# A change to a kernel

A Trainium2 kernel in raw Bass. Each change is traced through the code before it is run; then its result is given, and at the end why.

## The inputs

From the reference program:

~~~python
D_MODEL = 1024
BATCH = 1
SEQ = 1024
DEPTH = 1
DEC_BATCH = 8
DEC_SEQ = 8
PAST_LEN = 1024
PAGE_SIZE = 128
N_HEADS = 8
QK_NOPE = 64
QK_ROPE = 32
V_HEAD = 64
Q_RANK = 384
KV_RANK = 256
MLA_WIDTH = N_HEADS * V_HEAD
QK_SCALE = (QK_NOPE + QK_ROPE) ** -0.5
ROPE_BASE = 10000.0
Q_BLOCK = 128
N_GROUPS = 8
GROUP_DIM = 64
GMLP_WIDTH = N_GROUPS * GROUP_DIM
CHUNK = 128
OFF_KV = Q_RANK
OFF_KR = OFF_KV + KV_RANK
OFF_G = OFF_KR + QK_ROPE
IN_COLS = OFF_G + 2 * GMLP_WIDTH
MIX_WIDTH = MLA_WIDTH + GMLP_WIDTH
D_FF = -(-8 * D_MODEL // (3 * 256)) * 256
EPS = 1e-6
kernel_name = "hymba_mla_gmlp_decoder_step"
_drawn_inputs = setup_inputs
def setup_inputs(seed: int = 0) -> dict:
    key = jax.random.key(seed)
    ks = iter(jax.random.split(key, 32))
    f32 = jnp.float32
    def nrm(shape, scale):
        return jax.random.normal(next(ks), shape, f32) * scale
    def gain(shape):
        return 1.0 + 0.05 * jax.random.normal(next(ks), shape, f32)
    n_pages = PAST_LEN // PAGE_SIZE
    n_used = DEC_BATCH * n_pages
    n_pool = n_used + (n_used + 3) // 4
    page_table = jax.random.permutation(next(ks), n_pool)[:n_used].reshape(DEC_BATCH, n_pages).astype(jnp.int32)
    return {
        "x_prompt": nrm((BATCH, SEQ, D_MODEL), 1.0),
        "x_sample": nrm((DEC_BATCH, DEC_SEQ, D_MODEL), 1.0),
        "cache_ckv": nrm((DEPTH, n_pool, PAGE_SIZE, KV_RANK), 1.0),
        "cache_krope": nrm((DEPTH, n_pool, PAGE_SIZE, QK_ROPE), 1.0),
        "page_table": page_table,
        "norm1_g": gain((DEPTH, D_MODEL)),
        "w_in": nrm((DEPTH, D_MODEL, IN_COLS), D_MODEL ** -0.5),
        "q_norm_g": gain((DEPTH, Q_RANK)),
        "w_q_up": nrm((DEPTH, Q_RANK, N_HEADS * (QK_NOPE + QK_ROPE)), Q_RANK ** -0.5),
        "kv_norm_g": gain((DEPTH, KV_RANK)),
        "w_uk": nrm((DEPTH, KV_RANK, N_HEADS, QK_NOPE), KV_RANK ** -0.5),
        "w_uv": nrm((DEPTH, KV_RANK, N_HEADS, V_HEAD), KV_RANK ** -0.5),
        "v_norm_g": gain((DEPTH, GMLP_WIDTH)),
        "v_norm_b": nrm((DEPTH, GMLP_WIDTH), 0.02),
        "w_spatial": nrm((DEPTH, N_GROUPS, CHUNK, CHUNK), CHUNK ** -0.5),
        "b_spatial": 1.0 + nrm((DEPTH, N_GROUPS, CHUNK), 0.1),
        "out_norm_mla_g": gain((DEPTH, MLA_WIDTH)),
        "out_norm_gmlp_g": gain((DEPTH, GMLP_WIDTH)),
        "w_out": nrm((DEPTH, MIX_WIDTH, D_MODEL), MIX_WIDTH ** -0.5),
        "norm2_g": gain((DEPTH, D_MODEL)),
        "w_gate": nrm((DEPTH, D_MODEL, D_FF), D_MODEL ** -0.5),
        "w_up": nrm((DEPTH, D_MODEL, D_FF), D_MODEL ** -0.5),
        "w_down": nrm((DEPTH, D_FF, D_MODEL), D_FF ** -0.5),
        "final_norm_g": gain((D_MODEL,)),
    }
def setup_inputs(seed=0):
    import zlib
    import numpy as np
    out = dict(_drawn_inputs(seed))
    spreads = {}
    factors = {'v_norm_b': 2.873}
    for name, (base, spread) in spreads.items():
        noise = np.random.default_rng([zlib.crc32(name.encode()), seed]).standard_normal(out[name].shape)
        drawn = base * np.exp(spread * noise) if base else spread * noise
        out[name] = __import__('jax').numpy.asarray(drawn.astype(out[name].dtype))
    for name, factor in factors.items():
        out[name] = (out[name] * factor).astype(out[name].dtype)
    return out
~~~

## The kernel

This version passes the check below. Parts that the changes do not touch are left out, as marked.

~~~python
from contextlib import ExitStack
import concourse.bass as bass
from concourse import mybir
F32 = mybir.dt.float32
F32R = mybir.dt.float32r
I32 = mybir.dt.int32
ALU = mybir.AluOpType
ACT = mybir.ActivationFunctionType
AX = mybir.AxisListType
P = 128
D = 1024
SEQ = 1024
NB, TS = 8, 8
NS = NB * TS
T = SEQ + NS
KD = D // P
H = 8
NOPE, ROPE, VH = 64, 32, 64
QK = NOPE + ROPE
QR, KVR = 384, 256
KQ, KC = QR // P, KVR // P
G, GD = 8, 64
GW = G * GD
KG = GW // P
FF = 2816
NF = FF // P
PAGES, PAGE, POOL = 8, 128, 80
EPS = 1e-6
SCALE = QK ** -0.5
CH = [(0, 384), (384, 384), (768, 320)]
NC = len(CH)
CH1 = [(0, 128), (128, 256), (384, 384), (768, 320)]
J_N2 = 0
J_N3 = J_N2 + 2 * NC
J_N4 = J_N3 + NC
J_N5 = J_N4 + NC
NT = 9
XT = 10
XT_AT = [*range(0, SEQ, P), T - P, SEQ]
XT_BATCH = (0, 1, 3, 6, XT)
PAIRS = H // 2
UNITS = 4 * PAIRS
REC = 2 * KVR + ROPE
BLOCKS = P // ROPE
CB = 6
DUOS = NB // 2
NEW = PAGES * PAGE
GEN = 2 * NC + 2
AMONG = range(1, 1 + 2 * KC)
N_V, N_SP, N_U, N_IN = 0, 4, 5, 9
N_HEAD = N_IN + KQ + KC + 1
N_OUT = N_HEAD + 2 * PAIRS
N_FF = N_OUT + 2 * KD
MIXED = [*range(KG, 2 * KG), *range(KG)]
U_SPLITS = (2, 3, 4, 4)
U_LAG = 4
TURNS = NF // 2
HALF, SUB = T // 2, T // 4
KH = KD // 2
ROWS_OUT = [*range(KH, KD), *range(KH)]
OUT_STEPS = [(i, 2 * (i // KD) + c) for i in range(2 * KD - 2) for c in range(2)]
OUT_STEPS += [(i, c) for c in (2, 3) for i in (2 * KD - 2, 2 * KD - 1)]
ADDED_1, ADDED_2 = KD - 2, 2 * KD - 5
# ... lines 64 to 69 stand in the diff
B_TERMS = {M2: ((0, 1),), M6: ((0, 1), (1, 1)), M4: ((2, 1), (0, -1)), M1: ((0, 1), (3, 1)),
           M3: ((1, 1), (3, -1)), M5: ((3, 1),), M7: ((2, 1), (3, 1))}
TARGETS = {M2: ((2, 1), (3, -1)), M6: ((3, 1),), M4: ((0, 1), (2, 1)), M1: ((0, 1), (3, 1)),
           M3: ((1, 1), (3, 1)), M5: ((1, 1), (0, -1)), M7: ((0, 1),)}
STEPS = (PROD + 1) * TURNS
RING = 4
SLOTS = (0, 2, 3, 1)
LAST, LATE = STEPS - 2 * TURNS, STEPS - TURNS
A_MADE = (M2, M6, M1, M7, M5)
LOADS = {p: 3 if p == M3 else 0 if p == M7 else len(A_TERMS[p]) for p in range(PROD)}
PASSES = PROD + 1
COLUMNS = ((HALF, HALF), (0, SUB), (SUB, SUB))
def mixed_order(c):
    return MIXED if c < 3 else range(2 * KG)
def rows(t):
    return P if t < NT - 1 else NS
def xt_rows(b):
    return min(P, T - XT_AT[b])
def xt_of(t):
    return t if t < NT - 1 else XT - 1
def raw_count(n):
    return 16 * (n // 2 + (n < 2))
def offsets(n):
    return [*range(0, n - P + 1, P)] + ([n - P] if n % P else [])
def tr_count(u):
    return 12 * (u // 2) + 4 * (u % 2)
def gen_order(p):
    return range(GEN) if p else (*range(2, GEN), 0, 1)
def gen_place(p, i):
    return GEN * p + gen_order(p).index(i) + 1
def gen_bank(p, i):
    return i % 4 if p else (7, 3, 2, 7, 3, 0, 1, 2)[i]
def gens_at(u, kt):
    return range(2 * kt, 2 * kt + 2) if u % 4 == 3 and u + 1 < UNITS and kt < 4 else ()
def row_at(u, kt):
    qi = kt - (4 if u % 4 == 3 else 0)
    return qi if u + 1 < UNITS and 0 <= qi < 4 else None
def row_late(u, kt):
    return u % 4 == 3 and kt == 4
def prob_at(qt):
    return P * (qt * (qt + 1) // 2)
def build(nc, d):
    ctx = ExitStack()
    with ctx:
        class Region:
            def __init__(self, start, end=None):
                self.start, self.here, self.end = start, start, end
            def put(self, name, shape, dt=F32):
                n = 4
                for s in shape[1:]:
                    n *= s
                t = nc.alloc_sbuf_tensor_at(name, shape, dt, offset=self.here)
                self.here += (n + 31) // 32 * 32
                assert self.end is None or self.here <= self.end, name
                return t
        small = Region((nc.sbuf_base + 63) // 64 * 64)
        ident = small.put("ident", [P, P])
        ones = small.put("ones", [P, P])
        picked = small.put("picked", [P, 3, P])
        g1, gq, gkv = small.put("g1", [P, KD]), small.put("gq", [P, KQ]), small.put("gkv", [P, KC])
        g_mla, g_gmlp = small.put("g_mla", [P, KG]), small.put("g_gmlp", [P, KG])
        g2, gf = small.put("g2", [P, KD]), small.put("gf", [P, KD])
        bs, bs8 = small.put("bs", [P, G]), small.put("bs8", [NS, G])
        pages = small.put("pages", [1, NB * PAGES], I32)
        mhalf = small.put("mhalf", [P, 1])
        stat6, mv = small.put("stat6", [P, 2, 6]), small.put("mv", [P, 2, 2])
        sums = small.put("sums", [P, 3])
        ms, rt = small.put("ms", [P, 4, 3]), small.put("rt", [P, 4, 3])
        ve, rv, ssq = (small.put(n, [P, 4]) for n in ("ve", "rv", "ssq"))
        nmx, sm, rsm = (small.put(n, [P, 4]) for n in ("nmx", "sm", "rsm"))
        warm = small.put("warm", [P, 1])
# ... lines 141 to 159 left out
        xt = Region(X0, nc.sbuf_usable_end).put("xt", [P, 3, D])
# ... lines 161 to 260 left out
        sqy = reg.put("sqy", [P, KH, HALF])
        aHL[4:4] = [Region(B0 + 3 * 16 * HALF * 2 + 4096 * r).put(f"aHL{7 + r}", [P, 2, 512], F32R) for r in range(RING)]
        sqt = Region(V0 + 16384).put("sqt", [P, 2, KH, SUB])
        reg = Region(V0, V0 + 8192)
        rs5 = reg.put("rs5", [P, HALF])
        ms5, rt5 = reg.put("ms5", [P, 3, 5]), reg.put("rt5", [P, 3, 5])
        ps = ctx.enter_context(nc.psum_tensor("ps", [P, 8, 512], F32))
# ... lines 268 to 281 left out
        nm_sq, nm_sum, nm_pick, nm_mean, nm_pow, nm_spread = (
            sem("nm_" + n) for n in ("sq", "sum", "pick", "mean", "pow", "spread"))
# ... lines 284 to 317 left out
        dn, dn_ev, y_add, y_last = (sem(n) for n in ("dn", "dn_ev", "y_add", "y_last"))
        n5_sq, n5_add, n5_t, n5_x = sem("n5_sq"), sem("n5_add"), sem("n5_t"), sem("n5_x")
# ... lines 320 to 386 left out
        def _(sp_):
# ... lines 388 to 448 left out
            def fetch(b, numbers):
                for j, page in enumerate(numbers):
# ... lines 451 to 561 left out
            def load_down(t):
# ... lines 563 to 565 left out
                for x, (a, _) in enumerate(A_TERMS[p]):
# ... lines 567 to 594 left out
            for h, (c0, n) in enumerate(COLUMNS):
# ... lines 596 to 603 left out
        def _(pool):
            def split(n, hi, lo, width=1024):
# ... lines 606 to 610 left out
                pool.tensor_scalar(hi, r, 1.0, 0.0, ALU.mult, ALU.add).then_inc(split_hi, 1)
# ... lines 612 to 614 left out
            def fold(j, sq, k, n, done):
# ... lines 616 to 618 left out
                pool.tensor_tensor(sq[:, 0:k, 0:n], sq[:, 0:k, 0:n], sq[:, k:2 * k, 0:n], ALU.add).then_inc(sq_fold, 1)
# ... lines 620 to 628 left out
            def add_squares(i):
# ... lines 630 to 632 left out
                pool.tensor_tensor(sqa[:, :], sqa[:, :], sqb[:, i % 2, :], ALU.add).then_inc(n4_added, 1)
            pool.memset(ones[:, :], 1.0).then_inc(made, 1)
# ... lines 635 to 653 left out
            for t in range(NT + 1):
# ... lines 655 to 661 left out
                for j, at in enumerate(U_SPLITS):
# ... lines 663 to 705 left out
            def query_lo(p):
                for hh in range(2):
                    for c, (c0, n) in enumerate(CH):
# ... lines 709 to 713 left out
            def normalise(u):
                for qi in range(3):
# ... lines 716 to 719 left out
                    pool.tensor_tensor(row, row, rsm[:, r % 4:r % 4 + 1].broadcast_to((P, n)),
                                       ALU.mult).then_inc(s_pn, 1)
# ... lines 722 to 766 left out
            def add_quarter(c):
# ... lines 768 to 770 left out
                pool.tensor_tensor(sqa[:, cols], sqa[:, cols], sqb[:, 0, cols], ALU.add).then_inc(n4_added, 1)
# ... lines 772 to 791 left out
            for h in range(len(COLUMNS)):
                k = len(offsets(COLUMNS[h][1]))
                pool.wait_ge(nm_mean, J_N5 + h + 1)
                pool.tensor_tensor(rt5[:, h, 0:k], ms5[:, h, 0:k], mhalf[:, :].broadcast_to((P, k)),
                                   ALU.pow).then_inc(nm_pow, 1)
        @block.tensor
        def _(pe):
# ... lines 799 to 802 left out
            def sum_squares(j, bank, sq, k, n):
                pe.wait_ge(nm_sq, j + 1)
                for kk in range(k):
                    last = nc.tensor.matmul(ps[:, bank, 0:n], ones[:, :], sq[:, kk, 0:n], start=kk == 0,
# ... lines 807 to 810 left out
            def spread(j, bank, n):
                pe.wait_ge(nm_pow, j + 1)
                for i, o in enumerate(offsets(n)):
# ... lines 814 to 816 left out
            def keep_busy(bank, times):
                for _ in range(times):
                    nc.tensor.matmul(ps[:, bank, 0:P], ones[:, :], ones[:, :], start=True, stop=True)
# ... lines 820 to 888 left out
            for m in range(KQ + KC + 1):
                pe.wait_ge(split_lo, N_IN + m + 1)
                s = m % 2
                for c, (c0, n) in enumerate(CH):
# ... lines 893 to 1157 left out
            def row_sum(bank, sources, i, o):
                for x, src in enumerate(sources):
                    last = nc.tensor.matmul(ps[:, bank, 500 + i:501 + i], src[:, o:o + P], ones[:, 0:1],
                                            start=x == 0, stop=x == len(sources) - 1)
                return last
            def row_sums(g, bank, sources, at):
                for i, o in enumerate(at):
                    last = row_sum(bank, sources, i, o)
                last.then_inc(nm_sum, 1)
            half_at = [SUB * x + o for x in range(2) for o in offsets(SUB)]
            for q, (i, c) in enumerate(OUT_STEPS):
# ... lines 1169 to 1180 left out
                for j, k in enumerate(mixed_order(c)):
# ... lines 1182 to 1194 left out
                if q == 2 * KD + 3:
                    pe.wait_ge(nm_pow, J_N4 + 1)
                    for x in range(2):
                        for j, o in enumerate(offsets(SUB)):
# ... lines 1199 to 1202 left out
                elif q == len(OUT_STEPS) - 2:
                    pe.wait_ge(n4_sq, 2 * KD)
                    pe.wait_ge(n4_added, ADDED_2 + 1)
                    row_sums(1, 6, (sqa[:, :], sqb[:, 1, :]), offsets(SUB))
            spread(J_N4 + 1, 6, SUB)
            def first_turn():
                for j in range(PROD):
# ... lines 1210 to 1216 left out
                    for g, part_s in order:
# ... lines 1218 to 1246 left out
                        if j == 0 and (g, s) == (0, 0):
                            pe.wait_ge(n4_sq, 2 * KD + 2)
                            pe.wait_ge(n4_added, ADDED_2 + 2)
                            row_sums(2, 7, (sqa[:, :], sqb[:, 1, :]), [SUB + o for o in offsets(SUB)])
# ... lines 1251 to 1258 left out
                        if j == 0:
                            pe.wait_ge(added, SUMS * i + (g - 3))
                        elif j == 1:
                            pe.wait_ge(added, SUMS * i + (g - 1))
                        elif j == 3:
                            pe.wait_ge(kept, 2 * i + (g + 1))
                        else:
                            pe.wait_ge(added, SUMS * i + {2: (1, 2), 4: (3, 4), 5: (5, 6), 6: (8, 10)}[j][g])
                        for s in range(2):
                            cols = slice(SUB * s, SUB * s + SUB)
                            for k in range(KH):
                                at = slice(512 * g + P * k, 512 * g + P * k + P)
                                last = mm3(ps[:, b + s, 0:SUB], w[:, 0, at], w[:, 1, at], xH[j][:, k, cols],
                                           xL[j][:, k, cols], k == 0, k == KH - 1)
                        last.then_inc(prod, 1)
            first_turn()
            with pe.Fori(0, (TURNS - 3) // 2) as i:
                for r in range(2):
                    turn(2 * i + (1 + r), 1 - r)
            turn(TURNS - 2, 1)
            turn(TURNS - 1, 0)
            def token_sums(h, sources, bank, n, gap):
                for x, src in enumerate(sources):
                    for i, o in enumerate(offsets(n)):
                        last = nc.tensor.matmul(ps[:, bank + gap * i, 500 + i:501 + i], src[:, o:o + P], ones[:, 0:1],
                                                start=x == 0, stop=x == len(sources) - 1)
                last.then_inc(nm_sum, 1)
            def token_spread(h, banks):
                pe.wait_ge(nm_pow, J_N5 + h + 1)
                n = COLUMNS[h][1]
                for x, b in enumerate(banks):
                    for c in range(0, SUB, P):
                        a, z = SUB * x + c, min(SUB * x + c + P, SUB * x + SUB)
                        while a < z:
                            i = next(i for i, o in enumerate(offsets(n)) if o <= a < o + P)
                            o = offsets(n)[i]
                            e = min(z, o + P)
                            last = nc.tensor.matmul(ps[:, b, a - SUB * x:e - SUB * x],
                                                    repeated(rt5[:, h, i:i + 1]), ident[:, a - o:e - o],
                                                    start=True, stop=True)
                            a = e
                last.then_inc(nm_spread, 1)
            for t in range(STEPS):
                p, k = t // TURNS, t % TURNS
                if t == LAST + 7:
                    pe.wait_ge(n5_add, 4)
                    pe.wait_ge(dn_ev, KH * M7)
                    token_sums(0, [sqh[:, 0, :]], 1, HALF, 0)
                elif t == LAST + 10:
                    token_spread(0, (5, 7))
                elif t == LATE + 5:
                    pe.wait_ge(n5_add, 9)
                    token_sums(1, [sqt[:, 0, 0, :]], 0, SUB, 0)
                elif t == LATE + 8:
                    token_spread(1, (2,))
                pe.wait_ge(dn_lo, lows(t))
                w, x = weights_of(t), bHL[t % RING]
                for o in range(KH):
                    if p == M7 + 1 and k == 0:
                        pe.wait_ge(nm_mean, J_N5 + 1)
                        if o >= 2:
                            pe.wait_ge(rs_x, 3)
                    elif k == 0 and p:
                        pe.wait_ge(dn_ev, KH * (p - 1) + o + 1)
                    elif k == 0:
                        pe.wait_ge(added, SUMS * TURNS + o - 3)
                    at = slice(P * o, P * o + P)
                    for s in range(2) if p < M7 else (p - M7,):
                        cols = slice(SUB * s, SUB * s + SUB) if p < M7 else slice(0, SUB)
                        last = mm3(ps[:, 2 * o + s, 0:SUB], w[:, 0, at], w[:, 1, at], x[:, 0, cols], x[:, 1, cols],
                                   k == 0, k == TURNS - 1)
# ... lines 1330 to 1344 stand in the diff
        @block.scalar
        def _(act):
            def hi(out, x, scale=1.0):
                return nc.scalar.activation(out, x, ACT.Copy, scale=scale)
            def load_table(function):
                act.wait_ge(made, 4)
                nc.scalar.activation(warm[:, :], ones[:, 0:1], function)
            def squares(j, out, x):
                nc.scalar.activation(out, x, ACT.Square).then_inc(nm_sq, 1)
            def square_rows(b):
                m = xt_rows(b)
                act.wait_ge(ld_xt[b % 3], 16 * (b // 3 + 1 + (b % 3 < 2)))
                nc.scalar.activation(xt[0:m, b % 3, :], xt[0:m, b % 3, :], ACT.Square,
                                     accum_out=ssq1[0:m, b:b + 1]).then_inc(n1_sq, 1)
            def hi1(c):
                c0, n = CH1[c]
                act.wait_ge(ld_x[c], 16)
                for k in range(KD):
                    hi(hH[:, k, c0:c0 + n], x1[:, k, c0:c0 + n], g1[:, k:k + 1]).then_inc(n1_hi, 1)
            act.wait_ge(ld_g1, 16)
            hi1(0)
            hi1(1)
            load_table(ACT.Gelu)
            hi1(2)
            for b in range(3):
                square_rows(b)
            for t in range(NT + 1):
                if t == 2:
                    hi1(3)
                elif t == 3:
                    for b in range(3, 6):
                        square_rows(b)
                elif t == 5:
                    for b in range(6, XT):
                        square_rows(b)
                    act.wait_ge(ld_const, CONST)
                    hi(cmaskR[:, :], cmask[:, :]).then_inc(made_r, 1)
                    hi(identR[:, :], ident[:, :]).then_inc(made_r, 1)
                if t < NT:
                    m = rows(t)
                    act.wait_ge(v_ready, t + 1)
                    act.wait_ge(n1_pow, sum(at <= xt_of(t) for at in XT_BATCH))
                    nc.scalar.activation(v_tile(t), ps[0:m, t % 4, :], ACT.Gelu,
                                         scale=rv1[0:m, xt_of(t):xt_of(t) + 1]).then_inc(v_gelu, 1)
                if t >= 2:
                    act.wait_ge(v_fin, t - 1)
                    hi(vH[:, t - 2, :], v_tile(t - 2)).then_inc(v_hi, 1)
            act.wait_ge(v_lo, NT - 1)
            for t in range(NT + U_LAG):
                if t < NT:
                    m = rows(t)
                    act.wait_ge(u_ready, t + 1)
                    if t >= 2:
                        act.wait_ge(u_sq, t - 1)
                    nc.scalar.activation(ut[0:m, t % 2, :], ps[0:m, (t + 1) % 4, :], ACT.Gelu,
                                         scale=rv1[0:m, xt_of(t):xt_of(t) + 1]).then_inc(u_gelu, 1)
                if 1 <= t <= NT:
                    w = t - 1
                    m, s = rows(w), w % 4
                    act.wait_ge(u_g, w + 1)
                    nc.scalar.activation(ut[0:m, w % 2, :], mix[0:m, w, :], ACT.Square,
                                         accum_out=ssq[0:m, s:s + 1]).then_inc(u_sq, 1)
                if t >= U_LAG:
                    w = t - U_LAG
                    m = rows(w)
                    act.wait_ge(u_tr, w + 1)
                    hi(gT[:, :, P * w:P * w + m],
                       ps[:, 5 + w % 2, :].rearrange("p (k n) -> p k n", k=KG)[:, :, 0:m]).then_inc(u_out, 1)
            def move(q):
                c0, n = CH[q % NC]
                m = q // NC
# ... lines 1416 to 1764 left out
            for t in range(2, STEPS):
# ... lines 1766 to 1770 left out
                if t == LAST + 1:
# ... lines 1772 to 1774 left out
                    square(sqy[:, :, :], slice(KH, KD), slice(0, HALF), n5_sq)
# ... lines 1776 to 1784 left out
                elif t == LATE + 4:
                    act.wait_ge(y_last, KH)
                    square(sqt[:, 0, :, :], slice(0, KH), slice(0, SUB), n5_sq)
            for o in range(KH):
                act.wait_ge(y_last, KH + o + 1)
                square(sqt[:, 1, o, :], o, slice(SUB, HALF), n5_t)
        @block.vector
        def _(dve):
            def scaled(out, x, gain, factor):
                return nc.vector.scalar_tensor_tensor(out, x, gain, factor, ALU.mult, ALU.mult)
            def columns(j, bank, width, n, eps=None):
                full, k = n // P, len(offsets(n))
# ... lines 1797 to 1799 left out
                last = nc.vector.tensor_tensor(picked[:, 0:full, :],
                                               ps[:, bank, 0:full * P].rearrange("p (i n) -> p i n", n=P),
                                               ident[:, :].unsqueeze(1).broadcast_to((P, full, P)), ALU.mult)
                if k > full:
                    last = nc.vector.tensor_tensor(picked[:, full, :], ps[:, bank, n - P:n], ident[:, :],
                                                   ALU.mult)
                last.then_inc(nm_pick, 1)
                dve.wait_ge(nm_pick, 2 * j + 1)
                nc.vector.tensor_reduce(sums[:, 0:k], picked[:, 0:k, :], AX.X, ALU.add).then_inc(nm_pick, 1)
                dve.wait_ge(nm_pick, 2 * j + 2)
                if eps is None:
                    nc.vector.tensor_scalar(ms[:, j % 4, 0:k], sums[:, 0:k], 1.0 / width, EPS,
                                            ALU.mult, ALU.add).then_inc(nm_mean, 1)
                else:
                    nc.vector.scalar_tensor_tensor(ms[:, j % 4, 0:k], sums[:, 0:k], 1.0 / width, eps,
                                                   ALU.mult, ALU.add).then_inc(nm_mean, 1)
# ... lines 1816 to 1820 left out
            def low1(c, ks=range(KD)):
                c0, n = CH1[c]
                for k in ks:
                    dve.wait_ge(n1_hi, KD * c + k + 1)
                    nc.vector.scalar_tensor_tensor(hL[:, k, c0:c0 + n], x1[:, k, c0:c0 + n], g1[:, k:k + 1],
                                                   hH[:, k, c0:c0 + n], ALU.mult, ALU.subtract).then_inc(n1_lo, 1)
            def mean1(b):
                cols = slice(XT_BATCH[b], XT_BATCH[b + 1])
                dve.wait_ge(n1_sq, cols.stop)
                nc.vector.tensor_scalar(q1[:, cols], ssq1[:, cols], 1.0 / D, EPS, ALU.mult, ALU.add).then_inc(n1_mean, 1)
# ... lines 1831 to 1838 left out
            for t in range(NT + 1):
# ... lines 1840 to 1843 left out
                elif t == 5:
                    mean1(3)
                    dve.wait_ge(n1_mean, len(XT_BATCH) - 1)
                    nc.vector.tensor_scalar(eq1[:, :], q1[:, 0:3 * NC], EPS, None, ALU.mult).then_inc(n1_mean, 1)
                if t < NT:
# ... lines 1849 to 1854 left out
                    nc.vector.tensor_scalar(ve[0:m, t % 4:t % 4 + 1], mv[0:m, s, 1:2], EPS, None,
                                            ALU.add).then_inc(v_ve, 1)
                if t >= 1:
# ... lines 1858 to 1860 left out
                    nc.vector.tensor_scalar(x, x, mv[0:m, w % 2, 0:1], rv[0:m, w % 4:w % 4 + 1], ALU.subtract,
                                            ALU.mult).then_inc(v_nd, 1)
                    dve.wait_ge(v_nd, 2 * w + 1)
                    nc.vector.tensor_tensor(x, x, vgb[0:m, 0, :], ALU.mult).then_inc(v_nd, 1)
                    dve.wait_ge(v_nd, 2 * w + 2)
                    nc.vector.tensor_tensor(x, x, vgb[0:m, 1, :], ALU.add).then_inc(v_fin, 1)
                for j, at in enumerate(U_SPLITS):
                    if t == at:
                        weights_lo(N_U + j, gw(uwL, j), gw(uwH, j))
            for g in range(G):
                dve.wait_ge(sp_ready, g + 1)
                nc.vector.tensor_scalar(mix[:, 0:8, GD * g:GD * g + GD],
                                        ps[:, 4 + g % 4, :].rearrange("p (c n) -> p c n", c=8),
                                        bs[:, g:g + 1], None, ALU.add).then_inc(sp_free, 1)
            dve.wait_ge(sp_ready, G + 1)
            grp = "p (g n) -> p g n"
            nc.vector.tensor_tensor(mix[0:NS, 8, :].rearrange(grp, g=G), ps[0:NS, 4, :].rearrange(grp, g=G),
                                    bs8[:, :].unsqueeze(2).broadcast_to((NS, G, GD)), ALU.add).then_inc(sp_free, 1)
            dve.wait_ge(sp_free, G + 1)
            for t in range(NT + 1):
                if t < NT:
                    m = rows(t)
                    dve.wait_ge(u_gelu, t + 1)
                    nc.vector.tensor_tensor(mix[0:m, t, :], ut[0:m, t % 2, :], mix[0:m, t, :],
                                            ALU.mult).then_inc(u_g, 1)
                if t >= 1:
# ... lines 1887 to 1889 left out
                    nc.vector.tensor_scalar(ve[0:m, s], ssq[0:m, s], 1.0 / GW, EPS, ALU.mult,
                                            ALU.add).then_inc(v_ve, 1)
                    dve.wait_ge(v_rv, NT + w + 1)
                    nc.vector.tensor_scalar(mix[0:m, w, :], mix[0:m, w, :], rv[0:m, s], None,
                                            ALU.mult).then_inc(u_gn, 1)
# ... lines 1895 to 1897 left out
            def fold_squares2(j):
# ... lines 1899 to 1901 left out
                if j < NC:
                    nc.vector.tensor_tensor(sq[:, 0, :], sq[:, 0, :], sq[:, 2, :], ALU.add).then_inc(n2_fold, 1)
                    dve.wait_ge(n2_fold, 2 * j + 1)
                nc.vector.tensor_tensor(sq[:, 0, :], sq[:, 0, :], sq[:, 1, :], ALU.add).then_inc(n2_fold, 1)
# ... lines 1906 to 1919 left out
            nc.vector.tensor_tensor(csr[NOPE:P, :], csr[NOPE:P, :], cs[NOPE:P, :], ALU.mult).then_inc(kr_a, 1)
# ... lines 1921 to 1934 left out
            def rope_key(c):
# ... lines 1936 to 1938 left out
                nc.vector.tensor_tensor(kr[NOPE:QK, cols], ps[NOPE:QK, b, 0:n], csr[NOPE:QK, cols],
                                        ALU.mult).then_inc(kr_a, 1)
                if c:
                    dve.wait_ge(kr_ok, c)
                nc.vector.tensor_tensor(qr2[NOPE:QK, 0:n], ps[QK:P, b, 0:n], csr[QK:P, cols],
                                        ALU.mult).then_inc(kr_a, 1)
                dve.wait_ge(kr_a, 2 * c + 3)
                nc.vector.tensor_tensor(kr[NOPE:QK, cols], kr[NOPE:QK, cols], qr2[NOPE:QK, 0:n],
                                        ALU.add).then_inc(kr_ok, 1)
            dve.wait_ge(kr_a, 1)
            dve.wait_ge(z_ready, NC * (KQ + KC + 1))
            def move_gen(p, i):
                dve.wait_ge(gen_ready, gen_place(p, i))
                b = gen_bank(p, i)
                if i >= 2:
# ... lines 1954 to 1960 left out
                    nc.vector.scalar_tensor_tensor(qt_[NOPE:P, j % 3, 0:n], ps[NOPE:P, b, 0:n], SCALE,
                                                   cs[NOPE:P, cols], ALU.mult, ALU.mult).then_inc(gen_free, 1)
# ... lines 1963 to 1976 left out
            def invert(r):
# ... lines 1978 to 1985 left out
                if qi == 3:
# ... lines 1987 to 1989 left out
                    nc.vector.tensor_scalar(row, row, rsm[:, s], None, ALU.mult).then_inc(s_pd, 1)
# ... lines 1991 to 2024 left out
            nc.vector.tensor_tensor(rep[NOPE:P, :].rearrange("p (j n) -> p j n", j=BLOCKS),
                                    ident[NOPE:P, NOPE:QK].unsqueeze(1).broadcast_to((P - NOPE, BLOCKS, ROPE)),
                                    ident[NOPE:P, QK:P].unsqueeze(1).broadcast_to((P - NOPE, BLOCKS, ROPE)),
                                    ALU.add).then_inc(made_r, 1)
# ... lines 2029 to 2048 left out
            def sample_max(g):
# ... lines 2050 to 2052 left out
                nc.vector.tensor_tensor(new, new, smask[:, g, :], ALU.add).then_inc(sp_masked, 1)
# ... lines 2054 to 2079 left out
            def scale_heads(c, bank):
# ... lines 2081 to 2083 left out
                nc.vector.tensor_tensor(x, x, ps[:, bank, 0:n].unsqueeze(1).broadcast_to((P, KG, n)),
                                        ALU.mult).then_inc(n3_x, 1)
# ... lines 2086 to 2105 left out
            def mixed_low(c, js):
                cols = slice(SUB * c, SUB * c + SUB)
                for j in js:
# ... lines 2109 to 2111 left out
                    nc.vector.scalar_tensor_tensor(mL[:, k, cols], x[:, k % KG, cols], gain[:, k % KG:k % KG + 1],
                                                   mH[:, k, cols], ALU.mult, ALU.subtract).then_inc(m_lo, 1)
            def add_rows(q):
# ... lines 2115 to 2121 left out
                nc.vector.tensor_tensor(x, x, ps[:, q % 4, 0:SUB], ALU.add).then_inc(w_free, 1)
# ... lines 2123 to 2135 left out
            def weight_sums(i):
# ... lines 2137 to 2141 left out
                nc.vector.tensor_tensor(s2[:, 0, :], a[:, 2, :], a[:, 3, :], ALU.add).then_inc(s_add, 1)
# ... lines 2143 to 2151 left out
            def row_means(g, bank, out):
                dve.wait_ge(nm_sum, J_N4 + g + 1)
                k = out.shape[1]
                nc.vector.tensor_scalar(out, ps[:, bank, 500:500 + k], 1.0 / D, EPS,
                                        ALU.mult, ALU.add).then_inc(nm_mean, 1)
# ... lines 2157 to 2175 left out
            def add_squares(i):
                dve.wait_ge(n4_sq, i + 1)
                dve.wait_ge(n4_added, ADDED_1 + i - KD - 1)
                nc.vector.tensor_tensor(sqa[:, :], sqa[:, :], sqb[:, i % 2, :], ALU.add).then_inc(n4_added, 1)
# ... lines 2180 to 2231 left out
            def summed(i, out, x, g, b, count, sums):
                dve.wait_ge(prod, 2 * PROD * i + count)
                dve.wait_ge(added, SUMS * i + sums)
                nc.vector.tensor_tensor(halves(out[:, g, :]), halves(x[:, g, :]), pair(b + 2 * g),
                                        ALU.add).then_inc(added, 1)
            def block11(i, g):
                dve.wait_ge(kept, 2 * i + (g + 1))
                if isinstance(i, int) and i == 0:
                    dve.wait_ge(prod, 3 + g)
                    nc.vector.tensor_tensor(halves(bufC[:, g, :]), halves(bufP[:, g, :]), pair(4 + 2 * g),
                                            ALU.add).then_inc(added, 1)
# ... lines 2243 to 2270 left out
            def times(i, buf, gates, sums):
                dve.wait_ge(gated, 4 * i + gates)
                dve.wait_ge(added, SUMS * i + sums)
                nc.vector.tensor_tensor(buf[:, 1, :], buf[:, 0, :], buf[:, 1, :], ALU.mult).then_inc(blocks, 1)
# ... lines 2275 to 2323 left out
                times(i, bufC, 1, 2)
                for g in range(2):
                    u2(i, g)
                for g in range(2):
                    u3(i, g)
                for g in range(2):
                    block22_u4(i, g)
                times(i, bufD, 2, 10)
                if last:
                    down_sum(0)
                    down_sum(1)
                    down_low(0)
                for g in range(2):
                    block21(i, g)
                times(i, bufC, 3, 12)
                for g in range(2):
                    block12(i, g)
                if last:
                    down_low(1)
                times(i, bufP, 4, 14)
            def down_sum(t):
                p, k = t // TURNS, t % TURNS
                if p < M7 and len(A_TERMS[p]) == 2:
                    dve.wait_ge(ff_full[SLOTS[t % RING]], raw_loads(t))
                    x = araw[:, SLOTS[t % RING], :, :]
                    nc.vector.tensor_tensor(x[:, 0, :], x[:, 0, :], x[:, 1, :],
                                            ALU.add if A_TERMS[p][1][1] > 0 else ALU.subtract).then_inc(a_sum, 1)
                elif p == M3:
                    dve.wait_ge(ff_full[SLOTS[t % RING]], raw_loads(t))
                    nc.vector.tensor_tensor(a7[:, k, :], a7[:, k, :], araw[:, SLOTS[t % RING], 1, :],
                                            ALU.subtract).then_inc(a_sum, 1)
            def act_sum(t):
                p, k = t // TURNS, t % TURNS
                terms = () if p >= M7 else B_TERMS[p]
                if p == M5:
                    nc.vector.tensor_tensor(b7[:, k, :], ab[2][:, k, :], ab[3][:, k, :], ALU.add).then_inc(b_sum, 1)
                elif len(terms) == 2:
                    if (before := b_sum_before(t)) is not None:
                        dve.wait_ge(dn_lo, 2 * before + 2)
                    for b, _ in terms:
                        wait_act(dve, b, k)
                    nc.vector.tensor_tensor(bsum[:, b_sum_slot(t), :], ab[terms[0][0]][:, k, :],
                                            ab[terms[1][0]][:, k, :],
                                            ALU.add if terms[1][1] > 0 else ALU.subtract).then_inc(b_sum, 1)
            def down_low(t):
                if t < LATE:
                    dve.wait_ge(dn_hi, highs(t, 0))
                    w = weights_of(t)
                    nc.vector.tensor_tensor(w[:, 1, :], w_down(t), w[:, 0, :], ALU.subtract).then_inc(dn_lo, 1)
                dve.wait_ge(dn_hi, highs(t, 1))
                x = bHL[t % RING][:, :, 0:SUB if t >= LAST else HALF]
                nc.vector.tensor_tensor(x[:, 1, :], act_of(t), x[:, 0, :], ALU.subtract).then_inc(dn_lo, 1)
            def add_part(p, x):
                b, sign = TARGETS[p][x // 2]
                r = slice(2 * (x % 2), 2 * (x % 2) + 2)
                dve.wait_ge(dn_ev, KH * p + r.stop)
                for j in range(2):
                    dve.wait_ge(ld_x[2 * (b // 2) + j], 64)
                if adds_to(p) + x:
                    dve.wait_ge(y_add, adds_to(p) + x)
                nc.vector.tensor_tensor(y_block(b)[:, r, :], y_block(b)[:, r, :], part[:, r, :],
                                        ALU.add if sign > 0 else ALU.subtract).then_inc(y_add, 1)
            with dve.Fori(0, (TURNS - 3) // 2) as i:
                for r in range(2):
                    turn(2 * i + (1 + r))
            turn(TURNS - 2)
            turn(TURNS - 1, last=True)
            def fold(x, rows, ready):
                dve.wait_ge(n5_sq, ready)
                nc.vector.tensor_tensor(x[:, 0:rows, :], x[:, 0:rows, :], x[:, rows:2 * rows, :],
                                        ALU.add).then_inc(n5_add, 1)
# ... lines 2395 to 2401 stand in the diff
                if h:
                    dve.wait_ge(nm_spread, J_N5 + h + 1)
                else:
                    dve.wait_ge(rs_x, 3)
                c0, n = COLUMNS[h]
                x = x2[:, k, c0:c0 + n]
                scaled(x, x, gf[:, k:k + 1], ps[:, 2 if h == 1 else 7, 0:n] if h else rs5[:, :]).then_inc(n5_x, 1)
            def add_last(s, o):
                dve.wait_ge(dn, sums_done(M7 + s, o))
                dve.wait_ge(y_add, adds_to(M7))
                x = x2[:, o, SUB * s:SUB * s + SUB]
                nc.vector.tensor_tensor(x, x, ps[:, 2 * o + s, 0:SUB], ALU.add).then_inc(y_last, 1)
            for t in range(2, STEPS):
                down_sum(t)
                act_sum(t)
                if t >= 3:
                    down_low(t - 1)
                if TURNS <= t < LATE and t % TURNS in range(RING - 1, RING - 1 + 2 * len(TARGETS[t // TURNS - 1])):
                    add_part(t // TURNS - 1, t % TURNS - RING + 1)
                if t == LAST + 5:
                    fold(sqh[:, KH:KD, :], 2, 2)
                elif t == LAST + 6:
                    fold(sqh[:, 0:KH, :], 2, 3)
                elif t == LAST + 7:
                    dve.wait_ge(n5_add, 2)
                    nc.vector.tensor_tensor(sqh[:, 0:2, :], sqh[:, 0:2, :], sqh[:, KH:KH + 2, :],
                                            ALU.add).then_inc(n5_add, 1)
                    dve.wait_ge(n5_add, 3)
                    fold(sqh, 1, 3)
                elif t == LATE:
                    token_means(0)
                elif t == LATE + 1:
                    fold(sqy, 2, 1)
                    dve.wait_ge(n5_add, 5)
                    fold(sqy, 1, 1)
                elif t == LATE + 3:
                    for o in range(KH):
                        add_last(0, o)
                    for k in range(2):
                        scale_y(0, k)
                elif t == LATE + 5:
                    fold(sqt[:, 0, :, :], 2, 4)
                    dve.wait_ge(n5_add, 7)
                    fold(sqt[:, 0, :, :], 1, 4)
                    dve.wait_ge(n5_add, 8)
                    nc.vector.tensor_tensor(sqt[:, 0, 0, :], sqt[:, 0, 0, :], sqy[:, 0, 0:SUB],
                                            ALU.add).then_inc(n5_add, 1)
                elif t in (LATE + 4, LATE + 6, LATE + 7):
                    k = 2 * (t - LATE - 4) + 2 if t == LATE + 4 else 2 * (t - LATE - 4)
                    for k in range(k, k + 2):
                        scale_y(0, k)
                elif t == LATE + 9:
                    token_means(1)
            down_low(STEPS - 1)
            for k in range(KD):
                scale_y(1, k)
            for o in range(KH):
                add_last(1, o)
            def gain_y(k):
                x = x2[:, k, SUB:HALF]
                if k < KH:
                    dve.wait_ge(n5_t, k + 1)
                nc.vector.tensor_scalar(x, x, gf[:, k:k + 1], None, ALU.mult).then_inc(n5_gain, 1)
            def factor_y(k):
                dve.wait_ge(n5_gain, KD)
                dve.wait_ge(nm_spread, J_N5 + 3)
# ... lines 2468 to 2476 stand in the diff
                factor_y(k)
def _by_tile(v, k):
    return v.reshape(k, P).T
def _pieces(w, k, step=P):
    m = w.shape[1] // step
    return w.reshape(k, P, m, step).transpose(2, 1, 0, 3).reshape(m, P, k * step)
def kernel(**inputs):
    import numpy as np
    import concourse.bacc as bacc
    from concourse.bass_utils import run_bass_kernel_spmd
    a = {k: np.asarray(v) for k, v in inputs.items()}
    f = np.float32
    x = np.concatenate([a["x_prompt"].reshape(SEQ, D), a["x_sample"].reshape(NS, D)])
    arr = {"x": x.T.reshape(KD, P, T).transpose(1, 0, 2), "x_tok": x}
    w_in = a["w_in"][0]
    o_kr = QR + KVR
    o_u = o_kr + ROPE
    o_v = o_u + GW
    half = ROPE // 2
    arr["w_v"] = w_in[:, o_v:].reshape(4, 2, P, GW).transpose(0, 2, 1, 3).reshape(4, P, 1024)
    arr["w_u"] = w_in[:, o_u:o_v].reshape(4, 2, P, GW).transpose(0, 2, 1, 3).reshape(4, P, 1024)
    k_rope = w_in[:, o_kr:o_u]
    k_tile = np.concatenate([np.zeros((D, NOPE), f), k_rope, k_rope[:, half:], k_rope[:, :half]], 1)
    arr["w_in"] = _pieces(np.concatenate([w_in[:, :o_kr], k_tile], 1), KD)
    arr["w_sp"] = a["w_spatial"][0].transpose(2, 0, 1).reshape(P, G * P)
    wbd = np.zeros((NB, TS, G, NB, TS), f)
    for b in range(NB):
        wbd[b, :, :, b, :] = a["w_spatial"][0][:, :TS, :TS].transpose(2, 0, 1)
    arr["wbd"] = wbd.reshape(NS, G, NS)
    arr["bs"] = a["b_spatial"][0].T
    arr["bs8"] = np.tile(a["b_spatial"][0][:, :TS].T, (NB, 1))
    arr["vgb"] = np.broadcast_to(np.stack([a["v_norm_g"][0], a["v_norm_b"][0]]), (P, 2, GW))
    wq = a["w_q_up"][0].reshape(QR, H, QK)
    wq = np.concatenate([wq, wq[:, :, NOPE + half:], wq[:, :, NOPE:NOPE + half]], 2)
    wq = _pieces(wq.reshape(QR, H * P), KQ, 2 * P)
    wk = _pieces(a["w_uk"][0].reshape(KVR, H * NOPE), KC)
    arr["w_qk"] = np.concatenate([wq, wk], 2)
    arr["w_uv"] = _pieces(a["w_uv"][0].reshape(KVR, H * VH), KC)
    arr["w_ukT"] = a["w_uk"][0].transpose(2, 1, 0)
    arr["w_uvr"] = a["w_uv"][0].reshape(KC, P, GW).transpose(1, 0, 2)
    pool = a["cache_ckv"].shape[1]
    rec = np.zeros((pool, P, REC), f)
    ckv = a["cache_ckv"][0]
    rec[:, :, 0:KVR] = ckv.transpose(0, 2, 1).reshape(pool, KC, P, PAGE).transpose(0, 2, 1, 3).reshape(pool, P, KVR)
    rec[:, :, KVR:2 * KVR] = ckv
    arr["cache"] = rec
    rec[:, :, 2 * KVR:REC] = a["cache_krope"][0].reshape(pool, BLOCKS, ROPE, ROPE).transpose(0, 1, 3, 2).reshape(
        pool, P, ROPE)
    arr["pages"] = a["page_table"].reshape(1, NB * PAGES)
    arr["w_out"] = _pieces(a["w_out"][0], 2 * KG)
    gate, up = (_pieces(a[key][0], KD).reshape(TURNS, 2, P, 2, 512) for key in ("w_gate", "w_up"))
    arr["w_gu"] = np.stack([gate, up], 4).transpose(0, 1, 3, 2, 4, 5).reshape(4 * TURNS, P, 1024)
    arr["w_dn"] = a["w_down"][0].reshape(TURNS, 2, P, 2, 512).transpose(3, 1, 0, 2, 4).reshape(4, TURNS, P, 512)
    for name, key, k in (("g1", "norm1_g", KD), ("gq", "q_norm_g", KQ), ("gkv", "kv_norm_g", KC),
                         ("g_mla", "out_norm_mla_g", KG), ("g_gmlp", "out_norm_gmlp_g", KG),
                         ("g2", "norm2_g", KD)):
        arr[name] = _by_tile(a[key][0], k)
    arr["gf"] = _by_tile(a["final_norm_g"], KD)
    pos = np.concatenate([np.arange(SEQ), np.tile(NEW + np.arange(TS), NB)]).astype(f)
    inv = (10000.0 ** (-np.arange(half, dtype=f) / half)).astype(f)
    ang = (pos[None, :] * inv[:, None]).astype(f)
    cs = np.zeros((P, T), f)
    cs[NOPE:QK] = np.tile(np.cos(ang), (2, 1))
    cs[QK:P] = np.concatenate([-np.sin(ang), np.sin(ang)])
    arr["cs"] = cs
    arr["ident"] = np.eye(P, dtype=f)
    arr["cmask"] = np.where(np.arange(P)[None, :] <= np.arange(P)[:, None], 0, -1e30).astype(f)
    b_, t_ = np.arange(NS) // TS, np.arange(NS) % TS
    qtok = np.arange(NS) % TS
    see = (b_[None, None, :] == np.arange(NB)[None, :, None]) & (t_[None, None, :] <= qtok[:, None, None])
    hide = np.where(see, 0, -1e30).astype(f)
    arr["smask"] = hide.reshape(NS, NB // 2, 2, NS).transpose(2, 0, 1, 3).reshape(P, NB // 2, NS)
# ... lines 2549 to 2558 left out
    y = got["out_y"].transpose(1, 0, 2).reshape(D, T).T
    c = got["out_ckv_out"].transpose(1, 0, 2).reshape(KVR, T).T
    k = got["out_kr_out"].T
    return (y[:SEQ].reshape(1, SEQ, D), y[SEQ:].reshape(NB, TS, D),
# ... lines 2563 to 2565 left out
~~~

## The check

Each version is built for the chip and then run in the instruction-level simulator with its race detector on. The run must end, and the outputs must be finite and agree with the reference within bounds. A version can fail by a data race, a semaphore race, a deadlock, NaN or inf, wrong values, a read of memory that it has not written, or a refusal by the build. The simulator fills memory that was never written with NaN and refuses most reads of bytes that still belong to an earlier tile.

## Change 1, to the kernel above

~~~diff
--- before.py
+++ after.py
@@ -64,6 +64,7 @@
 PROD = 7
 SUMS = 14
 GATE_UP = ((0, 2, 4), (1, 3, 6))
+TAIL_BANKS = (4, 6, 0)
 M2, M6, M4, M1, M3, M5, M7 = range(7)
 A_TERMS = {M2: ((2, 1), (3, 1)), M6: ((2, 1), (0, -1)), M4: ((3, 1),), M1: ((0, 1), (3, 1)),
            M3: ((0, 1),), M5: ((0, 1), (1, 1)), M7: ((1, 1), (3, -1))}
@@ -1330,15 +1331,18 @@
                     if k == TURNS - 1 or o == KH - 1:
                         last.then_inc(dn, 1)
             pe.wait_ge(n5_add, 6)
-            for o in range(KH):
-                pe.wait_ge(n5_t, o + 1)
+            pe.wait_ge(y_last, KH)
+            for i, c in enumerate(offsets(SUB)):
+                nc.tensor.matmul(ps[:, TAIL_BANKS[i], 500:501], sqy[:, 0, SUB + c:SUB + c + P], ones[:, 0:1],
+                                 start=True, stop=False)
+            for o in range(3):
+                if o < 2:
+                    pe.wait_ge(n5_t, o + 1)
+                else:
+                    pe.wait_ge(n5_add, 10)
                 for i, c in enumerate(offsets(SUB)):
-                    if o == 0:
-                        pe.wait_ge(y_last, KH + i + 1)
-                        nc.tensor.matmul(ps[:, 1 + 2 * i, 500:501], sqy[:, 0, SUB + c:SUB + c + P], ones[:, 0:1],
-                                         start=True, stop=False)
-                    last = nc.tensor.matmul(ps[:, 1 + 2 * i, 500:501], sqt[:, 1, o, c:c + P], ones[:, 0:1],
-                                            start=False, stop=o == KH - 1)
+                    last = nc.tensor.matmul(ps[:, TAIL_BANKS[i], 500:501], sqt[:, 1, o, c:c + P], ones[:, 0:1],
+                                            start=False, stop=o == 2)
             last.then_inc(nm_sum, 1)
             pe.wait_ge(y_last, 2 * KH)
             token_spread(2, (7,))
@@ -2395,7 +2399,11 @@
             def token_means(h):
                 dve.wait_ge(nm_sum, J_N5 + h + 1)
                 k = len(offsets(COLUMNS[h][1]))
-                total = ps[:, 1:7:2, 500] if h == 2 else ps[:, 1 - h, 500:500 + k]
+                total = ps[:, TAIL_BANKS[0]:TAIL_BANKS[1] + 1:2, 500] if h == 2 else ps[:, 1 - h, 500:500 + k]
+                if h == 2:
+                    k = 2
+                    nc.vector.tensor_scalar(ms5[:, h, 2:3], ps[:, TAIL_BANKS[2], 500:501], 1.0 / D, EPS,
+                                            ALU.mult, ALU.add)
                 nc.vector.tensor_scalar(ms5[:, h, 0:k], total, 1.0 / D, EPS,
                                         ALU.mult, ALU.add).then_inc(nm_mean, 1)
             def scale_y(h, k):
@@ -2468,9 +2476,13 @@
                 x = x2[:, k:k + 2, SUB:HALF]
                 nc.vector.tensor_tensor(x, x, ps[:, 7, 0:SUB].unsqueeze(1).broadcast_to((P, 2, SUB)),
                                         ALU.mult).then_inc(n5_x, 2)
-            for k in range(KH, KD):
-                gain_y(k)
+            gain_y(KH)
+            dve.wait_ge(n5_t, KH)
+            nc.vector.tensor_tensor(sqt[:, 1, 2, :], sqt[:, 1, 2, :], sqt[:, 1, 3, :], ALU.add).then_inc(n5_add, 1)
+            gain_y(KH + 1)
+            gain_y(KH + 2)
             token_means(2)
+            gain_y(KH + 3)
             for k in range(KH):
                 gain_y(k)
             for k in range(0, KD, 2):
~~~

### Trace

1. The diff, hunk by hunk.
   - Constants: `TAIL_BANKS = (4, 6, 0)` is new.
   - Tensor tail: the third group's column sums move from PSUM banks 1, 3, 5 to 4, 6, 0. The per-bank waits `y_last >= KH + i + 1` become one `y_last >= KH`. The loop over four `sqt[:, 1, o]` rows becomes three, the third behind `n5_add >= 10`.
   - `token_means(2)`: one `tensor_scalar` over three banks becomes two `tensor_scalar` instructions, one for bank 0 and one for banks 4 and 6.
   - Vector tail: a new in-place add of `sqt[:, 1, 3]` into `sqt[:, 1, 2]`, incrementing `n5_add`. The `gain_y` calls for rows 4 to 7 are spread around it and around `token_means(2)`.

2. Shapes. T = 1088, HALF = 544, SUB = 272. `offsets(272)` is `range(0, 145, 128)` = 0, 128, then 144 because 272 is no multiple of 128, so there are three offsets and three banks. The last `sqy` slice is 272 + 144 = 416 to 544, inside HALF. The last `sqt` slice is 144 to 272, inside SUB.

3. Does `n5_add >= 10` name the new add? The increments in Vector order are: LAST+5 gives 1, LAST+6 gives 2, LAST+7 gives 3 and then `fold(sqh, 1, 3)` gives 4. LATE+1 gives 5 and 6. LATE+5 gives 7, 8, and 9 for the sum with `sqy`. The passing waits for 4 and 9 on the Tensor queue agree with this count. The new add is the tenth, so the wait is met by it alone.

4. Are all squares summed exactly once? `sqy[:, 0]` holds rows 4 to 7 after the two folds, and `n5_add >= 6` covers them. Then `sqt[:, 1, 0]` follows `n5_t >= 1` and `sqt[:, 1, 1]` follows `n5_t >= 2`. `sqt[:, 1, 2]`, now rows 2 plus 3, follows count 10. The add itself follows `dve.wait_ge(n5_t, KH)`, that is 4, after the last square. Rows 0 to 7 each appear once. The flags per bank are start on the `sqy` term and stop at `o == 2`.

5. Is bank 4, 6 or 0 still in use when the start matmuls write it?
   - In pass M7 (t = 66 to 76), `s` is 0, so row o uses bank 2*o: banks 0, 2, 4, 6. Their reader is `add_last(0, o)`, which increments `y_last` at LATE+3, up to 4. The wait `y_last >= KH` covers all four.
   - In the last pass `s` is 1, so the banks are 1, 3, 5, 7. `add_last(1, o)` may still be reading those while the new matmuls run, but the new ones write 4, 6, 0. No bank is shared.
   - Earlier evacuations of even banks were waited for through `dn_ev` before pass M7 wrote there.

6. Bank 0 has one more user. `token_sums(1, [...], 0, SUB, 0)` writes columns 500 to 502 there at LATE+5, and `token_means(1)` reads `ps[:, 0, 500:503]`. Could the new write at column 500 overtake that read? At LATE+8 the Tensor queue runs `token_spread(1, (2,))`, which begins with `pe.wait_ge(nm_pow, J_N5 + 2)`. Pool gives that count only after `nm_mean >= J_N5 + 2`, which is the increment on the read of bank 0. The new matmul comes later on the same queue, so the read is over.

7. Bank 2 holds the spread for `scale_y(1, k)`, which Vector reads around this time. It is not among 4, 6, 0. Bank 7 is written by `token_spread(2, (7,))`, still behind `y_last >= 2 * KH`.

8. Accumulation bits. The Trainium skill's page on PSUM says a `first_mm` matmul clears the bits of its whole 2 KiB bank in the quadrants it writes, and that two groups open at once in the same bank and quadrant cannot both use `first_mm`. Here three groups are open together, each in its own bank. Nothing later accumulates on old data in 4, 6 or 0.

9. `token_means(2)`. `ps[:, 4:7:2, 500]` selects banks 4 and 6, shape [P, 2], into `ms5[:, 2, 0:2]`, with `k = 2`. The other instruction takes bank 0, shape [P, 1], into `ms5[:, 2, 2:3]`. Index i = 0, 1, 2 maps to offsets 0, 128, 144, matching `rt5[:, h, i]` in `token_spread`. Each instruction has a single PSUM tensor input and an fp32 SBUF output, which is legal for Vector.

10. The first of these carries no increment. Can Pool read `ms5[:, 2, 2]` too early? Pool waits `nm_mean >= J_N5 + 3`, raised on completion of the second instruction. The skill's TensorE page states Vector is a strict FIFO, and the PSUM page says engine-attached updates fire on completion. `columns` does likewise: with n = 320, two `picked` writes share the second's increment. The two `ms5` writes do not overlap and neither reads the other, so the second's completion covers both.

11. `last.then_inc(nm_sum, 1)` sits on the matmul into bank 0 at o = 2. The skill says matmuls complete in program order, so banks 4 and 6 are complete too when `token_means(2)` passes its `nm_sum` wait.

12. Can the tail deadlock? Vector order: `add_last(1, 0..3)`, `gain_y(4)`, wait `n5_t >= 4`, add, `gain_y(5)`, `gain_y(6)`, `token_means(2)`. Scalar's final squares wait `y_last` 5 to 8, already issued by Vector, so `n5_t` reaches 4. Tensor then sees 10, raises `nm_sum`, and Vector goes on. Tensor's `y_last >= 8` was also given earlier. There is no cycle.

13. The moved gains. `gain_y(4..7)` write `x2` rows whose squares went to `sqy`; Vector already passed `n5_sq` for those in `fold(sqy, 2, 1)`. `gain_y(0..3)` keep `n5_t >= k + 1`. All eight still precede `factor_y`, which waits `n5_gain >= KD`, so the order among them changes no product or count.

14. Does the in-place add race on `sqt[:, 1, 2]`? Its writer, Scalar, is finished by `n5_t >= 4`; its only later reader, Tensor, waits for 10. The previous matmuls read rows 0 and 1 only. Nothing reads row 3 apart from the add.

15. Forecast: no fault follows from the printed lines. The riskiest new access is the start matmul into bank 0, closed by `pe.wait_ge(nm_pow, J_N5 + h + 1)` in `token_spread(1, (2,))` together with `pe.wait_ge(y_last, KH)`. The increment-free `ms5` write is next, closed by Vector's order. The version should pass.

Verdict before the run: it passes the check (chance of passing: 91 in 100).

### Result

The version passed the check. It also gave the right result on a Trainium2 chip.

## Why change 1 passed

A near version failed with a data race:

~~~text
PsumBankConflict: PSUM bank conflict (core 0): PE WRITE(ps) and the earlier DVE READ(ps) both use PSUM bank 2, partitions 0-31, and nothing orders them: the earlier instruction is DVE instruction #1223 and engine PE is only synchronized with DVE instructions through #1215.
[cut]
~~~

From that version to this one:

~~~diff
--- before.py
+++ after.py
@@ -65,4 +65,5 @@
 SUMS = 14
 GATE_UP = ((0, 2, 4), (1, 3, 6))
+TAIL_BANKS = (4, 6, 0)
 M2, M6, M4, M1, M3, M5, M7 = range(7)
 A_TERMS = {M2: ((2, 1), (3, 1)), M6: ((2, 1), (0, -1)), M4: ((3, 1),), M1: ((0, 1), (3, 1)),
@@ -1333,5 +1334,5 @@
             pe.wait_ge(y_last, KH)
             for i, c in enumerate(offsets(SUB)):
-                nc.tensor.matmul(ps[:, 2 + 2 * i, 500:501], sqy[:, 0, SUB + c:SUB + c + P], ones[:, 0:1],
+                nc.tensor.matmul(ps[:, TAIL_BANKS[i], 500:501], sqy[:, 0, SUB + c:SUB + c + P], ones[:, 0:1],
                                  start=True, stop=False)
             for o in range(3):
@@ -1341,5 +1342,5 @@
                     pe.wait_ge(n5_add, 10)
                 for i, c in enumerate(offsets(SUB)):
-                    last = nc.tensor.matmul(ps[:, 2 + 2 * i, 500:501], sqt[:, 1, o, c:c + P], ones[:, 0:1],
+                    last = nc.tensor.matmul(ps[:, TAIL_BANKS[i], 500:501], sqt[:, 1, o, c:c + P], ones[:, 0:1],
                                             start=False, stop=o == 2)
             last.then_inc(nm_sum, 1)
@@ -2399,5 +2400,9 @@
                 dve.wait_ge(nm_sum, J_N5 + h + 1)
                 k = len(offsets(COLUMNS[h][1]))
-                total = ps[:, 2:8:2, 500] if h == 2 else ps[:, 1 - h, 500:500 + k]
+                total = ps[:, TAIL_BANKS[0]:TAIL_BANKS[1] + 1:2, 500] if h == 2 else ps[:, 1 - h, 500:500 + k]
+                if h == 2:
+                    k = 2
+                    nc.vector.tensor_scalar(ms5[:, h, 2:3], ps[:, TAIL_BANKS[2], 500:501], 1.0 / D, EPS,
+                                            ALU.mult, ALU.add)
                 nc.vector.tensor_scalar(ms5[:, h, 0:k], total, 1.0 / D, EPS,
                                         ALU.mult, ALU.add).then_inc(nm_mean, 1)
~~~

The easiest place to break was the early start matmul. Before it stand only `pe.wait_ge(n5_add, 6)` and `pe.wait_ge(y_last, KH)`, plus earlier waits on the Tensor queue. `y_last` reaches 4 at `LATE + 3`, before `scale_y(1, k)`, which reads the spread in bank 2 after `down_low(STEPS - 1)`.

The near version wrote banks `2 + 2 * i` = 2, 4, 6, and its message names exactly a PE write against an earlier DVE read in bank 2. The reader is likely the last of the eight `scale_y(1, k)`, and #1215 likely the last `dn_lo` increment; the message prints neither name. The first wait that reaches past `scale_y(1, k)` is the later `n5_t` one, through `add_last(1, 0)`, too late for the start matmul.

`TAIL_BANKS = (4, 6, 0)` keeps bank 2 out. Banks 4 and 6 were last read by `add_last(0, o)`, covered by `y_last >= 4`. Bank 0 was last read by `token_means(1)`, covered by `pe.wait_ge(nm_pow, J_N5 + h + 1)` in `token_spread(1, (2,))`. The split read in `token_means(2)` follows the same banks.

The deciding rule, two engines unordered on one bank and quadrant, comes from the message and the Trainium skill's PSUM page. In the version before the change, `pe.wait_ge(n5_t, o + 1)` and `pe.wait_ge(y_last, KH + i + 1)` ordered that matmul after `scale_y(1, k)`.

The trace in hindsight. Steps 5 to 7 decided it: they name the last reader of banks 4, 6 and 0, and step 7 says bank 2 still holds the spread for `scale_y(1, k)` and "is not among 4, 6, 0". The near run bears out that bank 2 was the danger, although step 15 ranked bank 0 as riskiest. The pass and the correct chip result settle the increment-free `ms5` write of step 10 and the deadlock question of step 12 for this version.

To carry over. When a matmul is moved ahead of a wait or to another PSUM bank, list every other-engine reader of each new bank and find the wait on the Tensor queue that reaches past its last read, including spreads parked in a bank the sums do not otherwise use.
